# A change to a kernel

A Trainium2 kernel in raw Bass. Each change is traced through the code before it is run; then its result is given, and at the end why.

## The inputs

From the reference program:

~~~python
D_MODEL = 1024
BATCH = 1
SEQ = 256
DEPTH = 2
GRID_W = 64
CTX_LEN = 256
HEAD_DIM = 64
MIX_WIDTH = D_MODEL
A_HEADS = MIX_WIDTH // (2 * HEAD_DIM)
A_WIDTH = A_HEADS * HEAD_DIM
DECAY_LORA = 64
ICLR_LORA = 64
GATE_LORA = 128
B_HEADS = MIX_WIDTH // (2 * HEAD_DIM)
B_KV_HEADS = 2
WINDOW = 128
BLOCK = 128
C_HEADS = MIX_WIDTH // (2 * HEAD_DIM)
NA_KH = 8
NA_KW = 16
NA_QC = 16
NA_KC = 32
D_HEADS = MIX_WIDTH // (2 * HEAD_DIM)
D_KV_HEADS = 2
D_FF = 4 * D_MODEL
ROPE_BASE = 10000.0
NORM_EPS = 1e-6
GN_EPS = 64e-5
NEG_INF = -1e30
ATTN_SCALE = HEAD_DIM ** -0.5
N_EVEN = (DEPTH + 1) // 2
N_ODD = DEPTH // 2
A_IN = 3 * A_WIDTH + 2 * DECAY_LORA + 2 * ICLR_LORA + GATE_LORA
B_IN = (B_HEADS + 2 * B_KV_HEADS) * HEAD_DIM
C_IN = 3 * C_HEADS * HEAD_DIM
D_IN = (D_HEADS + 2 * D_KV_HEADS) * HEAD_DIM
EVEN_IN = A_IN + B_IN
ODD_IN = C_IN + D_IN
DEPTH_2 = 1
NSA_HEADS = 8
NSA_KV_GROUPS = 2
NSA_GROUP = NSA_HEADS // NSA_KV_GROUPS
NSA_HEAD_DIM = 64
ROPE_THETA = 500000.0
def setup_inputs(seed=0):
    out = dict(first_inputs(seed))
    for name, value in second_inputs(seed + 1).items():
        if name != "x":
            out[name + "_2"] = value
    return out
def setup_inputs(seed=0):
    import zlib
    import numpy as np
    out = dict(_drawn_inputs(seed))
    spreads = {}
    factors = {'a_w2': 8.0,
     'a_a0': 4.377,
     'a_gn_w': 3.195,
     'a_gn_b': 6.48,
     'b_sink': 8.0,
     'd_q_gain': 8.0,
     'd_k_gain': 8.0,
     'norm_mix_w_2': 4.207,
     'cmp_pe_k_2': 64.0,
     'cmp_pe_v_2': 64.0,
     'ret_gn_w_2': 8.0,
     'norm_ffn_w_2': 13.117,
     'ffn_conv_b_2': 26.881,
     'norm_final_w_2': 7.788,
     'c_rpb': 3.006}
    for name, (base, spread) in spreads.items():
        noise = np.random.default_rng([zlib.crc32(name.encode()), seed]).standard_normal(out[name].shape)
        drawn = base * np.exp(spread * noise) if base else spread * noise
        out[name] = jnp.asarray(drawn.astype(out[name].dtype))
    for name, factor in factors.items():
        out[name] = (out[name] * factor).astype(out[name].dtype)
    return out
~~~

## The kernel

This version passes the check below. Parts that the changes do not touch are left out, as marked.

~~~python
def program(nc, I, C, out):
    import math
    import concourse.bass as bass
    from concourse import mybir
    from contextlib import ExitStack
    F32, F32R = mybir.dt.float32, mybir.dt.float32r
    ALU = mybir.AluOpType
    ACT = mybir.ActivationFunctionType
    AX = mybir.AxisListType
    MUL, ADD, SUB, MAX = ALU.mult, ALU.add, ALU.subtract, ALU.max
    ctx = ExitStack()
    AREA = 53200
    WIN = []
    with ExitStack() as under:
        for i in range(AREA // 2048):
            WIN.append(under.enter_context(nc.sbuf_tensor(f"window{i}", [128, 2048], F32R)))
    arena = ctx.enter_context(nc.sbuf_tensor("arena", [128, AREA], F32))
    banks = [ctx.enter_context(nc.psum_tensor(f"bank{i}", [128, 512], F32)) for i in range(8)]
    class Op:
        def __init__(self, fn, waits, compute):
            self.fn, self.waits, self.compute, self.marked, self.value = fn, waits, compute, False, 0
    class Queue:
        def __init__(self, name, chain):
            self.name, self.chain, self.ops, self.tail, self.owed = name, chain, [], None, []
            self.sem = ctx.enter_context(nc.semaphore("s_" + name))
        def add(self, fn, after=(), compute=True, place=None):
            waits = [t for t in after if t is not None]
            if place is None:
                waits += self.owed
                self.owed = []
            for t in waits:
                if t[0] != "dma":
                    t[1].marked = True
            op = Op(fn, waits, compute)
            if place is None:
                self.ops.append(op)
            else:
                self.ops.insert(self.ops.index(place) + 1, op)
            if compute and (place is None or place is self.tail):
                self.tail = op
            return (self, op)
        def last(self):
            return None if self.tail is None else (self, self.tail)
    PE, VE, SC, GP, SP = Queue("pe", False), Queue("ve", True), Queue("sc", True), Queue("gp", True), Queue("sp", False)
    ENG = [PE, VE, SC, GP]
    def done():
        return [q.last() for q in ENG if q.last() is not None]
    def barrier():
        t = done()
        for q in ENG:
            q.owed = [x for x in t if x[0] is not q] + q.owed
    n_sem = [0]
    def new_sem():
        n_sem[0] += 1
        return ctx.enter_context(nc.semaphore(f"s_d{n_sem[0]}"))
    def load(q, pairs, after=()):
        s = new_sem()
        for i, (dst, src) in enumerate(pairs):
            q.add(lambda e, dst=dst, src=src: e.dma_start(dst, src).then_inc(s, 16) and None,
                  after if i == 0 else (), compute=False)
        return ("dma", s, 16 * len(pairs))
    top = [0]
    def sb(*shape):
        n = 1
        for x in shape:
            n *= x
        a = arena[:, top[0]:top[0] + n]
        top[0] += n
        assert top[0] <= AREA, top[0]
        if len(shape) == 2:
            a = a.rearrange("p (a b) -> p a b", a=shape[0])
        elif len(shape) == 3:
            a = a.rearrange("p (a b c) -> p a b c", a=shape[0], b=shape[1])
        return a
    def sb_aligned(*shape):
        top[0] = (top[0] + 2047) // 2048 * 2048
        return sb(*shape)
    def rr(a, dt=None):
        c = a.offset % AREA
        span = sum((n - 1) * step for step, n in list(a.ap)[1:])
        assert c // 2048 == (c + span) // 2048 < len(WIN), (c, span)
        w = WIN[c // 2048][:, :]
        if dt is not None:
            w = w.bitcast(dt)
        ap = [list(x) for x in a.ap]
        ap[0][0] = w.ap[0][0]
        return bass.AP(tensor=w.tensor, offset=(a.offset // AREA) * 2048 + c % 2048, ap=ap)
    class Pair:
        def __init__(self, hi, lo):
            self.hi, self.lo = hi, lo
    idle = [(b, ()) for b in banks]
    def take():
        assert idle, "no bank"
        return idle.pop(0)
    def give(b, *t):
        idle.append((b, t))
    def mm(o, l, r, start=True, stop=True, after=(), skip=False):
        return PE.add(lambda e: e.matmul(o, l, r, start=start, stop=stop, skip_group_check=skip), after)
    def tr(o, i, idn, after=()):
        return PE.add(lambda e: e.transpose(o, i, idn), after)
    def act(o, i, f, after=(), **k):
        return SC.add(lambda e: e.activation(o, i, f, **k), after)
    def tt(o, a, b, op, after=(), q=VE):
        return q.add(lambda e: e.tensor_tensor(o, a, b, op), after)
    def ts(o, a, s1, s2, op0, op1=None, after=(), q=VE):
        if op1 is None:
            return q.add(lambda e: e.tensor_scalar(o, a, s1, None, op0), after)
        return q.add(lambda e: e.tensor_scalar(o, a, s1, s2, op0, op1), after)
    def stt(o, a, s, b, op0, op1, after=(), q=VE):
        return q.add(lambda e: e.scalar_tensor_tensor(out=o, in0=a, scalar=s, in1=b, op0=op0, op1=op1), after)
    def cp(o, i, after=(), q=VE):
        if q is SC:
            return act(o, i, ACT.Copy, after)
        return q.add(lambda e: e.tensor_copy(o, i), after)
    def recip(o, i, after=()):
        return VE.add(lambda e: e.reciprocal(o, i), after)
    def rmax(o, i, after=()):
        return VE.add(lambda e: e.tensor_reduce(o, i, AX.X, MAX), after)
    def zero(o, after=(), q=GP, v=0.0):
        return q.add(lambda e: e.memset(o, v), after)
    flip = [0]
    def ev(o, i, after=()):
        flip[0] ^= 1
        return cp(o, i, after, SC if flip[0] else VE)
    def split(raw, hi, lo, after, q=None):
        t = act(rr(hi), raw, ACT.Copy, after)
        return tt(rr(lo), raw, rr(hi, F32), SUB, [t], q=q or VE)
    xt_at = top[0]
    XT, XH = sb(8, 512), sb(8, 512)
    X = Pair(XH, XT)
    NSLOT = 4
    RING = [sb(2048) for _ in range(NSLOT)]
    ring_top = top[0]
    HIGH = [sb(2048) for _ in range(3)]
    high_top = top[0]
    h_at = top[0]
    H = sb(4, 1024)
    gb_at = top[0]
    GB = sb(2, 1024)
    VC = sb(512)
    MOD = [sb(48, 2), sb(48, 2)]
    DER = sb(4, 8, 2)
    SV = sb(8, 32)
# ... lines 144 to 150 left out
    ring_free = [()] * NSLOT
    ring_at = [0]
    live = list(range(NSLOT))
    class Slot:
        pass
    def wload(parts):
        s = live[ring_at[0] % len(live)]
        ring_at[0] += 1
        for i, (dst, src) in enumerate(parts(RING[s])):
            SP.add(lambda e, dst=dst, src=src, s=s: e.dma_start(dst, src).then_inc(ring_sem[s], 16) and None,
                   ring_free[s] if i == 0 else (), compute=False)
            ring_n[s] += 16
        w = Slot()
        w.i, w.ap, w.tok, w.high = s, RING[s], ("dma", ring_sem[s], ring_n[s]), None
        return w
    def wfree(w, t):
        ring_free[w.i] = (t,)
        if w.high is not None:
            high_free[w.high] = (t,)
    high_free, high_at = [()] * 3, [0]
    early = [None]
    def part_ways(w, n):
        i = high_at[0] % 3
        high_at[0] += 1
        raw, hi = w.ap[:, 0:n], HIGH[i][:, 0:n]
        sc, ve = early[0] or (None, None)
        t = SC.add(lambda e: e.activation(rr(hi), raw, ACT.Copy), [w.tok, *high_free[i]], place=sc)
        t = VE.add(lambda e: e.tensor_tensor(rr(raw), raw, rr(hi, F32), SUB), [t], place=ve)
        early[0] = (SC.ops[-1], VE.ops[-1])
        w.high, w.tok = i, t
        return hi
    def cols(W, c0, n, k0=0, nk=8, whole=False):
        src = W[k0 * 128:(k0 + nk) * 128, c0:c0 + n].rearrange("(k p) f -> p k f", p=128)
        w = wload(lambda r: [(r[:, 0:nk * n].rearrange("p (k f) -> p k f", k=nk), src)])
        w.v = w.ap[:, 0:nk * n].rearrange("p (k f) -> p k f", k=nk)
        if whole:
            early[0] = (SC.ops[-1], VE.ops[-1]) if VE.ops else None
        else:
            w.v = Pair(part_ways(w, nk * n).rearrange("p (k f) -> p k f", k=nk), w.v)
        w.nk = nk
        return w
    def cols_of(W, pieces, nk=8):
        tot = sum(n for _, n in pieces)
        def parts(r):
            v = r[:, 0:nk * tot].rearrange("p (k f) -> p k f", k=nk)
            at, res = 0, []
            for c0, n in pieces:
                res.append((v[:, :, at:at + n], W[0:nk * 128, c0:c0 + n].rearrange("(k p) f -> p k f", p=128)))
                at += n
            return res
# ... lines 201 to 205 left out
    def mm3(o, l, r, start, stop, after=()):
        mm(o, rr(l[0]), rr(r[0]), start, False, after)
        mm(o, rr(l[0]), rr(r[1]), False, False)
        return mm(o, rr(l[1]), rr(r[0]), False, stop)
    def fm(w, f0, x, n, after=()):
        b, free = take()
        for k in range(w.nk):
            t = mm3(b[:, 0:n], [a[:, k, f0:f0 + 128] for a in (w.v.hi, w.v.lo)], [a[:, k, 0:n] for a in (x.hi, x.lo)],
                    k == 0, k == w.nk - 1, [w.tok, *free, *after] if k == 0 else ())
        return b, t
    def tm(w, f0, nf, x, tok, after=()):
        b, free = take()
        s = slice(tok * 128, tok * 128 + 128)
        for k in range(w.nk):
            t = mm3(b[:, 0:nf], [a[:, k, s] for a in (x.hi, x.lo)], [a[:, k, f0:f0 + nf] for a in (w.v.hi, w.v.lo)],
                    k == 0, k == w.nk - 1, [w.tok, *free, *after] if k == 0 else ())
        return b, t
    def by_tokens(w, f0, x, ntok, tmp):
        b, t = fm(w, f0, x, ntok * 128)
        t = cp(tmp[:, 0:ntok * 128], b[:, 0:ntok * 128], [t], SC)
        give(b, t)
        b, free = take()
        for k in range(ntok):
            t = tr(b[:, k * 128:k * 128 + 128], tmp[:, k * 128:k * 128 + 128], ident, [t, *free] if k == 0 else ())
        return b, t
    t_id = load(SC, [(ident, C["ident"]), (bones, C["bones"]), (sel, C["sel"])])
    def load_h(after=()):
        return load(SC, [(H[:, 0:2, :], I["x"][0].rearrange("(t p) d -> p t d", p=128)),
                         (H[:, 2:4, :], I["ctx"][0].rearrange("(t p) d -> p t d", p=128))], after)
    t_h = load_h()
    mark = top[0]
    VR = [sb(128) for _ in range(4)]
    place, row, pairs = {}, 0, []
    def vec(name, ap):
        nonlocal row
        n = ap.shape[0]
        place[name] = (row, n)
        done_ = 0
        while done_ < n:
            m = min(n - done_, 128 - row % 128)
            pairs.append((VR[row // 128][row % 128:row % 128 + m, :], ap[done_:done_ + m, :]))
            row += m
            done_ += m
    def rows(ap):
        return ap.rearrange("(n q) -> n q", q=128)
# ... lines 251 to 274 left out
    b, free = take()
# ... lines 276 to 279 left out
    give(b, t)
    def col(name, j=0, n=1):
        r = place[name][0]
        return VC[:, r + j:r + j + n]
# ... lines 284 to 286 left out
    top[0] = mark
    def modulation(i, f0=0, f1=24):
        for s in range(f0, f1):
            w = cols(I["w_ada"][i], s * 256, 256, whole=True)
            b, free = take()
            for k in range(8):
                q = 32 * (k % 4)
                t = mm(b[q:q + 32, 0:256], SV[:, k, :], w.v[:, k, :], k < 4, k >= 4, [w.tok, t_sv, *free] if k == 0 else ())
            wfree(w, t)
            r = arow[s % 2]
            t = cp(r, b[:, 0:256], [t, arow_free[s % 2]], SC)
            give(b, t)
            b, free = take()
            for f in range(2):
                t = mm(b[:, 2 * f:2 * f + 2], r[:, f * 128:f * 128 + 128], sel, after=[t, t_id, *free])
            arow_free[s % 2] = t
            bias = col("b_ada" + str(i), 2 * s, 2).unsqueeze(2).to_broadcast([128, 2, 2])
            t = tt(MOD[i][:, 2 * s:2 * s + 2, :], b[:, 0:4].rearrange("p (a s) -> p a s", s=2), bias, ADD, [t])
            give(b, t)
            yield t
    def run(*gens):
        gens = list(gens)
        while gens:
            for g in list(gens):
                if next(g, done) is done:
                    gens.remove(g)
    def gains(i, g, part, d):
        return stt(DER[:, d, :, :], MOD[i][:, part * 8:part * 8 + 8, :], 1.0,
                   col(g + str(i), 0, 8).unsqueeze(2).to_broadcast([128, 8, 2]), ADD, MUL)
    def spread(vecs, dst, after=()):
        for half in range(2):
            b, free = take()
            for j in range(4):
                t = mm(b[:, j * 128:j * 128 + 128], vecs(half * 4 + j).to_broadcast([128, 128]), ident,
                       after=[*after, *free] if j == 0 else ())
            t = ev(dst[:, half * 512:half * 512 + 512], b[:, :], [t])
            give(b, t)
        return t
    def gate_rows(i, g, part, d, streams):
        t = tt(DER[:, d, :, :], MOD[i][:, part * 8:part * 8 + 8, :],
               col(g + str(i), 0, 8).unsqueeze(2).to_broadcast([128, 8, 2]), MUL, done())
        for s in range(streams):
            spread(lambda k: DER[:, d, k, s:s + 1], GB[:, s, :], [t])
        return [SC.last(), VE.last()]
    def rstd_of(x, n, eps, k, junk, after=()):
        a, b_ = tiny[:, 4 * k:4 * k + 1], tiny[:, 4 * k + 1:4 * k + 2]
        t = act(junk, x, ACT.Square, after, accum_out=a)
        t = ts(b_, a, 1.0 / n, eps, MUL, ADD, [t])
        t = act(b_, b_, ACT.Sqrt, [t])
        return recip(tiny[:, 4 * k + 2:4 * k + 3], b_, [t]), tiny[:, 4 * k + 2:4 * k + 3]
# ... lines 337 to 361 left out
    def norm_turn(ntok, gain, shift, after=()):
        m = top[0]
        xn, junk = sb(ntok, 1024), sb(1024)
        for k in range(ntok):
            t, r = rstd_of(H[:, k, :], 1024, 1e-6, k, junk, [*after, *done()] if k == 0 else ())
            t = ts(xn[:, k, :], H[:, k, :], r, None, MUL, None, [t])
        r = turn(xn, ntok, X, gain, shift, [t, *done()])
        barrier()
        top[0] = m
        return r
    def out_proj(parts, x, ntok, O, after, ready=None, add=False):
        for c in range(4):
            bs = [take() for _ in range(ntok)]
# ... lines 375 to 391 left out
    def add_normed(O, ntok, after):
        m = top[0]
        junk = sb(1024)
        for k in range(ntok):
            t, r = rstd_of(O[:, k, :], 1024, 1e-6, k, junk, after if k == 0 else ())
            t = stt(O[:, k, :], O[:, k, :], r, GB[:, 0 if k < 2 else 1, :], MUL, MUL, [t])
            t = tt(H[:, k, :], H[:, k, :], O[:, k, :], ADD, [t])
        top[0] = m
        return t
    def ffn(i, ntok):
# ... lines 402 to 407 left out
        O = sb(ntok, 1024)
        W = I["w_ff2"][i]
# ... lines 410 to 429 left out
    def attend(items, after):
        m = top[0]
        NP, NT = 4, 3
        P = [GB.rearrange("p a b -> p (a b)")[:, i * 512:i * 512 + 512] for i in range(NP)]
        PT = [sb(512) for _ in range(NT)]
# ... lines 435 to 464 left out
        def second(i):
            it = items[i]
            b, free = take()
            for x, (c0, kw, _) in enumerate(it["kts"]):
                t = tr(b[0:kw, x * 128:x * 128 + 128], P[i % NP][:, c0:c0 + kw], ident,
                       [ready[i], *free] if x == 0 else ())
            p_free[i % NP] = (t,)
            nk = len(it["kts"])
            kw = max(k for _, k, _ in it["kts"])
            t = act(PT[i % NT][0:kw, 0:nk * 128], b[0:kw, 0:nk * 128], ACT.Copy, [t, *pt_free[i % NT]])
            give(b, t)
            ready[i] = t
# ... lines 477 to 499 left out
    def rotate(x, n, R, cos, sin, tmp, after, outs=None):
        b, free = take()
        t = mm(b[:, 0:n], R, x, after=[*after, *free])
        t1 = tt(tmp, b[:, 0:n], sin, MUL, [t])
        give(b, t1)
        tt(x, x, cos, MUL)
        for i, o in enumerate(outs or ()):
            s = slice(64 * i, 64 * i + 64)
            t = tt(o[s], x[s], tmp[s], ADD)
        return t if outs else tt(x, x, tmp, ADD)
    def head_sums(x, sq, n, after, scale=None):
        k = {} if scale is None else {"scale": scale}
        t = act(sq, x, ACT.Square, after, **k)
        b, free = take()
        t = mm(b[:, 0:n], bones, sq, after=[t, *free])
        return b, t
# ... lines 516 to 520 left out
    OT = sb_aligned(8, 512)
    m_out = top[0]
    pA = sb(15, 512)
# ... lines 524 to 530 left out
    mu0 = sb(15)
    t_z = zero(qZ, done())
    t_c = load(SC, [(Rx, C["Rax"]), (cosx, C["cosax"]), (sinx, C["sinax"]), (wmask, C["wmask"]),
                    (snk[0:1, :], I["b_sink"])], done())
    tt(mu0, col("a_mu_prev", 0, 15), col("a_mu_next", 0, 15), ADD)
    ts(mu0, mu0, -1.0, 1.0, MUL, ADD)
    W = I["w_in_even"][0]
    first_w = done()
    for j in range(15):
# ... lines 540 to 542 left out
        if j % 2 or j == 14:
            wfree(w, t)
        o = pA[:, j, :].rearrange("p (s t) -> p s t", s=2)
        i = b[:, :].rearrange("p (s t) -> p s t", s=2)
        t = act(pA[:, j, :], b[:, :], ACT.Identity, [t], scale=mu0[:, j:j + 1])
        stt(o[:, :, 1:256], i[:, :, 0:255], col("a_mu_prev", j), o[:, :, 1:256], MUL, ADD, [t])
        t = stt(o[:, :, 0:255], i[:, :, 1:256], col("a_mu_next", j), o[:, :, 0:255], MUL, ADD)
        give(b, t)
    for j in range(4):
# ... lines 552 to 554 left out
        if j % 2:
            wfree(w, t)
        t = ts(qB[:, j, :], b[:, 0:256], 0.125, None, MUL, None, [t, t_z])
        for i in range(2):
            s = slice(64 * i, 64 * i + 64)
            t = ts(qZ[s, 2 * j + i, 256:512], b[s, 256:512], 0.125, None, MUL)
        give(b, t)
    w = cols_of(W, [(2432, 64), (2432, 64), (2496, 64), (2496, 64)])
# ... lines 563 to 572 left out
    b, free = take()
    zero(tiny[0:1, 63:64], done(), VE)
    one = sb(128)
    t = zero(one, (), VE, 1.0)
    t = mm(b[:, 0:8], one[0:1, :], snk[0:1, :], after=[t, t_c, *free])
    snkb = sb(8)
    t = cp(snkb, b[:, 0:8], [t])
    give(b, t)
    m = top[0]
    tmp = sb(256)
    t = [t_c, *done()]
    for j in range(4):
        rotate(qB[:, j, :], 256, Rx, cosx, sinx, tmp, t, [qZ[:, 2 * j + i, 0:256] for i in range(2)])
        t = [VE.last()]
    for g in range(2):
        rotate(kB[:, g, 0:256], 256, Rx, cosx, sinx, tmp, t)
        t = [VE.last()]
    items = []
    for pair in range(4):
# ... lines 592 to 605 left out
                    n=256, mms=[(q, kB[:, g, 256:512], 0, 256)],
                    sink=snkb[:, h:h + 1], po=po, oc=qt * 128, begin=True, end=True,
                    kts=[(k * 128, 128, vB[:, 2 + k, g * 64:g * 64 + 64]) for k in range(2)],
                    open=h % 2 == 0 and qt == 0, close=OT[:, 4 + pair, 256:512] if h % 2 and qt else None))
    attend(items, done())
    barrier()
    top[0] = m_b
    CH0 = math.exp(-0.5)
    NCH = 4
    del live[2:]
    spare = [(xt_at, xt_at + 8192), (ring_top - 4096, high_top), (h_at, h_at + 4096), (gb_at, gb_at + 2048)]
    def sp(*shape):
        n = 1
        for x in shape:
            n *= x
        for i, (a0, a1) in enumerate(spare):
            if a1 - a0 >= n:
                spare[i] = (a0 + n, a1)
                keep, top[0] = top[0], a0
                r = sb(*shape)
                top[0] = keep
                return r
        return sb(*shape)
    sets = []
    for _ in range(4):
        z = Slot()
        z.P, z.Q, z.T, z.TT, z.LT, z.LK, z.MB, z.MK = [sp(NCH, 128) for _ in range(8)]
        zero(z.P, done())
        z.free = [zero(z.Q)]
        sets.append(z)
    ar, be, ka = [sp(2, 512) for _ in range(2)], [sp(512) for _ in range(2)], [sp(512) for _ in range(2)]
    ET, FF, RT = [[sp(8, 128) for _ in range(2)] for _ in range(3)]
    Vbd = sp(8, 128)
    zero(Vbd)
    kb, sg, cu, ex, kk = [sp(512) for _ in range(5)]
    w2s, a2s, g2s, scanm = [sp(512) for _ in range(4)]
    lvl, tri = sp(2, 6, 64), sp(2, 2, 128)
    PC, PN = sp(2, 8), sp(2, 8)
    Zb = sp(2, 2, 128)
    ka1 = sp(4)
    t_c = load(SC, [(w2s, I["a_w2"][0].rearrange("d l c -> (d l) c")), (a2s, I["a_a2"][0].rearrange("d l c -> (d l) c")),
                    (g2s, I["a_g2"][0]), (scanm, C["scanm"]), (lvl, C["lvl"]), (tri, C["tri"])], done())
    ts(ka1, col("a_k_a", 0, 4), -1.0, 1.0, MUL, ADD)
    act(pA[:, 12, :], pA[:, 12, :], ACT.Tanh, done())
    act(pA[:, 14, :], pA[:, 14, :], ACT.Sigmoid)
    c8 = lambda a: a.rearrange("p (c t) -> p c t", t=64)
    v4 = lambda b: b[:, :].rearrange("p (c t) -> p c t", t=128)
    twice = lambda a: a.unsqueeze(2).to_broadcast([128, NCH, 2, 64])
    two = lambda a: a.rearrange("p c (h t) -> p c h t", h=2)
    HV = [(0, 64), (64, 128)]
    def product(l, r, after):
        b, free = take()
        l, r = (x if isinstance(x, list) else [x] for x in (l, r))
        for c in range(NCH):
            for i in range(len(l)):
                t = mm(b[:, c * 128:c * 128 + 128], l[i](c), r[i](c), i == 0, i == len(l) - 1,
                       [*after, *free] if c == 0 and i == 0 else ())
        return b, t
    def turned(src, dst, after):
        b, free = take()
        for c in range(3):
            mm(b[:, c * 128:c * 128 + 128], src[:, c * 64:c * 64 + 128], ident, after=[*after, *free] if c == 0 else ())
        mm(b[0:64, 384:512], src[:, 192:256], ident)
        t = mm(b[64:128, 384:512], src[:, 0:64], ident)
        cp(dst[0:64, :, 0:64], v4(b)[0:64, :, 0:64], [t], SC)
        cp(dst[64:128, 1:4, 64:128], v4(b)[64:128, 0:3, 64:128], (), SC)
        t = cp(dst[64:128, 0, 64:128], v4(b)[64:128, 3, 64:128], (), SC)
        give(b, t)
        return t
    at_ = lambda m: (lambda c: m[:, c, :])
    def unit(z, p, d, half, prepared):
        c0 = half * NCH
        w0, w1 = c0 * 64, c0 * 64 + 256
        arv = ar[d].rearrange("p a (c t) -> p c a t", t=64)[:, c0:c0 + NCH]
        bev, kav, vv = (a[:, c0:c0 + NCH, :] for a in (c8(be[d]), c8(ka[d]), Vbd))
        for h0, h1 in HV:
            cp(z.P[h0:h1, :, h0:h1], bev[h0:h1], [*z.free, *prepared], SC)
            cp(z.Q[h0:h1, :, h0:h1], kav[h0:h1], [*z.free, *prepared], GP)
        dep = [SC.last(), GP.last(), *prepared, *z.free]
        yield
        for src, L, M in ((z.P, z.LT, z.MB), (z.Q, z.LK, z.MK)):
            b, t = product(at_(src), at_(arv), dep)
            tt(two(L), twice(v4(b)[:, :, 0:64]), two(tri[:, d, 0:1, :].to_broadcast([128, NCH, 128])), MUL, [t, t_c])
            t1 = tt(two(M), twice(v4(b)[:, :, 64:128]), two(tri[:, d, 1:2, :].to_broadcast([128, NCH, 128])), MUL)
            give(b, t1)
        yield
        lm = lambda d_, l: lvl[:, d_, l, :].unsqueeze(1).unsqueeze(1).to_broadcast([128, NCH, 2, 64])
        idc = ident.unsqueeze(1).to_broadcast([128, NCH, 128])
        b, free = take()
        for c in range(NCH):
            t = tr(b[:, c * 128:c * 128 + 128], z.LT[:, c, :], ident, [VE.last(), *free] if c == 0 else ())
        tt(two(z.T), two(v4(b)), lm(d, 0), MUL, [t])
        give(b, VE.last())
        tt(z.T, idc, z.T, SUB)
        tt(two(z.TT), two(z.LT), lm(1 - d, 0), MUL)
        t = tt(z.TT, idc, z.TT, SUB)
        yield
        for l in range(1, 6):
            b, t = product(at_(z.LT), at_(z.T), [t])
            t = tt(two(z.P), two(v4(b)), lm(d, l), MUL, [t])
            give(b, t)
            yield
            if l < 5:
                b, t1 = product(at_(z.TT), at_(z.P), [t])
            b2, t2 = product(at_(z.P), at_(z.TT), [t])
            if l < 5:
                t1 = tt(z.T, z.T, v4(b), SUB, [t1])
                give(b, t1)
            t = tt(z.TT, z.TT, v4(b2), SUB, [t2])
            give(b2, t)
            yield
        b, t1 = product(at_(z.LK), at_(vv), [t])
        t1 = cp(z.Q, v4(b), [t1], SC)
        give(b, t1)
        t2 = turned(ar[d][:, 0, w0:w1], z.LT, [t])
        yield
        b, t3 = product(at_(z.TT), at_(z.LT), [t2])
        t3 = act(z.P, v4(b), ACT.Copy, [t3], scale=-1.0)
        give(b, t3)
        b, t4 = product(at_(z.TT), at_(z.Q), [t1])
        t4 = act(z.T, v4(b), ACT.Copy, [t4], scale=-1.0)
        give(b, t4)
        yield
        while chains:
            yield
        b, t = product(at_(z.P), at_(z.MB), [t3])
        t = tt(two(RT[d][:, c0:c0 + NCH, :]), two(v4(b)), twice(arv[:, :, 1, :]), ADD, [t, PE.last()])
        give(b, t)
        turned(be[d][:, w0:w1], z.LK, [t3])
        t5 = turned(ka[d][:, w0:w1], z.TT, [t4])
        yield
        b, t = product(at_(z.P), at_(z.LK), [t5])
        t = tt(ET[d][:, c0:c0 + NCH, :], v4(b), idc, ADD, [t])
        give(b, t)
        b, t = product([at_(z.TT), at_(z.LK)], [at_(vv), at_(z.T)], [t5])
        t = tt(FF[d][:, c0:c0 + NCH, :], v4(b), PN[:, d, c0:c0 + NCH].unsqueeze(2).to_broadcast([128, NCH, 128]), MUL, [t])
        give(b, t)
        b, t = product([at_(vv), at_(z.T)], [at_(z.MK), at_(z.MB)], [t4])
        y = c8(OT[:, p, :])[:, c0:c0 + NCH, :]
        for h0, h1 in HV:
            blk_ = v4(b)[h0:h1, :, h0:h1]
            t = cp(y[h0:h1], blk_, [t]) if d == 0 else tt(y[h0:h1], y[h0:h1], blk_, ADD, [t])
        give(b, t)
        z.free = done()
    def prepare(p):
        r, k, v = pA[:, p, :], pA[:, 4 + p, :], pA[:, 8 + p, :]
        b, t = head_sums(k, sg, 512, done(), col("a_k_k", p))
        t = act(sg, b[:, :], ACT.Sqrt, [t])
        give(b, t)
        ts(sg, sg, 1e-12, None, MAX, None, [t])
        recip(sg, sg)
        stt(kk, k, col("a_k_k", p), sg, MUL, MUL)
        for q in range(2):
            turned(v[:, 256 * q:256 * q + 256], Vbd[:, 4 * q:4 * q + 4, :], done())
        for d in range(2):
            s = slice(64 * d, 64 * d + 64)
            b, free = take()
            t = mm(b[:, :], w2s[s, p * 128:p * 128 + 128], pA[s, 12, :], after=[t_c, *done(), *free])
            t = act(sg, b[:, :], ACT.Sigmoid, [t, VE.last()], bias=col("a_w0", 4 * d + p))
            give(b, t)
            b, free = take()
            t2 = mm(b[:, :], a2s[s, p * 128:p * 128 + 128], pA[s, 13, :], after=free)
            t2 = act(be[d], b[:, :], ACT.Sigmoid, [t2], bias=col("a_a0", 4 * d + p))
            give(b, t2)
            VE.add(lambda e: e.tensor_tensor_scan(cu, scanm, sg, 0.0, MUL, ADD), [t])
            t = act(PC[:, d, :], c8(cu)[:, :, 63], ACT.Exp, [VE.last()], scale=-CH0)
            if d == 0:
                tt(c8(ex), c8(cu)[:, :, 63:64].to_broadcast([128, 8, 64]), c8(cu), SUB)
                tt(cu, ex, sg, ADD, [t])
            else:
                tt(ex, cu, sg, SUB)
            t = act(sg, ex, ACT.Exp, [VE.last()], scale=-CH0)
            act(ex, ex, ACT.Exp, scale=CH0)
            t1 = act(cu, cu, ACT.Exp, scale=CH0)
            ts(ka[d], be[d], col("a_k_a", p), ka1[:, p:p + 1], MUL, ADD, [t2])
            tt(ka[d], ka[d], k, MUL)
            if d == 0:
                cp(kb, ka[d])
            else:
                tt(kb, kb, ka[d], ADD)
            tt(be[d], be[d], kk, MUL)
            tt(be[d], be[d], sg, MUL, [t])
            tt(ka[d], ka[d], sg, MUL)
            tt(ar[d][:, 0, :], cu, kk, MUL, [t1])
            tt(ar[d][:, 1, :], ex, r, MUL)
            if d == 0:
                cp(PN[:, d, 0:7], PC[:, d, 1:8])
                cp(PN[:, d, 7:8], PC[:, d, 0:1])
            else:
                cp(PN[:, d, 1:8], PC[:, d, 0:7])
                cp(PN[:, d, 0:1], PC[:, d, 7:8])
        t = stt(kb, kb, col("a_r_k", p), r, MUL, MUL)
        b, free = take()
        t = mm(b[:, :], bones, kb, after=[t, *free])
        t = tt(k, b[:, :], v, MUL, [t])
        give(b, t)
        return done()
    order = [[4, 5, 6, 7, 0, 1, 2, 3], [7, 6, 5, 4, 3, 2, 1, 0]]
    chains = []
    def chain(p, finished, pn):
        dep = finished
        yacc, tmp = OT[:, p, :], pA[:, p, :]
        z = [FF[d][:, order[d][0], :] for d in range(2)]
        for i in range(1, 8):
            cs = [order[d][i] for d in range(2)]
            if i < 7:
                b, free = take()
                for d in range(2):
                    t = mm(b[:, d * 128:d * 128 + 128], ET[d][:, cs[d], :], z[d], after=[*dep, *free] if d == 0 else ())
                zn = [Zb[:, i % 2, d, :] for d in range(2)]
                for d in range(2):
                    tz = stt(zn[d], b[:, d * 128:d * 128 + 128], pn[:, d, cs[d]:cs[d] + 1], FF[d][:, cs[d], :], MUL, ADD, [t])
                give(b, tz)
            b2, free2 = take()
            for d in range(2):
                t = mm(b2[:, d * 128:d * 128 + 128], z[d], RT[d][:, cs[d], :], after=[*dep, *free2] if d == 0 else ())
            for d in range(2):
                for h0, h1 in HV:
                    y = yacc[h0:h1, cs[d] * 64:cs[d] * 64 + 64]
                    t = tt(y, y, b2[h0:h1, d * 128 + h0:d * 128 + h1], ADD, [t])
            give(b2, t)
            z, dep = zn, [tz]
            yield
        chains.pop(0)
        b, free = take()
        t = mm(b[:, :], bones, yacc, after=[VE.last(), *free])
        t = stt(yacc, b[:, :], -1.0 / 64, yacc, MUL, ADD, [t])
        give(b, t)
        yield
        b, t = head_sums(yacc, tmp, 512, [t])
        t = ts(tmp, b[:, :], 1.0 / 64, 64e-5, MUL, ADD, [t])
        give(b, t)
        t = act(tmp, tmp, ACT.Sqrt, [t])
        yield
        recip(tmp, tmp, [t])
        tt(yacc, yacc, tmp, MUL)
        ts(yacc, yacc, col("a_gn_w", p), col("a_gn_b", p), MUL, ADD)
        tt(yacc, yacc, pA[:, 4 + p, :], ADD)
        b, free = take()
        t = mm(b[:, :], g2s[:, p * 128:p * 128 + 128], pA[:, 14, :], after=free)
        t = tt(yacc, b[:, :], yacc, MUL, [t])
        give(b, t)
    PNs = [sp(2, 8) for _ in range(4)]
    pending = []
    for p in range(4):
        PN = PNs[p]
        ok = prepare(p)
        units = [unit(sets[2 * d + h], p, d, h, ok) for d in range(2) for h in range(2)]
        ada = modulation(0, 8 + 4 * p, 12 + 4 * p) if p < 4 else ()
        run(*pending, *units, ada, modulation(1, 6 * p, 6 * p + 6))
        chains.append(p)
        pending = [chain(p, done(), PN)]
    run(*pending)
    barrier()
    live.extend((2, 3))
    ring_free[2] = ring_free[3] = tuple(done())
    high_free[:] = [tuple(done())] * 3
    early[0] = None
    t_h = load_h(done())
    top[0] = m_out
    OP = Pair(sb_aligned(8, 512), OT)
    early[0] = (SC.ops[-1], VE.ops[-1])
    for k in range(8):
        split(OT[:, k, :], OP.hi[:, k, :], OT[:, k, :], done() if k == 0 else ())
    r = done()
    gate_rows(0, "g_post_mix", 2, 2, 2)
    O = sb(4, 1024)
# ... lines 873 to 879 left out
    OT = sb_aligned(8, 256)
    m_c = top[0]
    Rx, cosx, sinx, cmask, flipm = sb(128), sb(256), sb(256), sb(256), sb(128)
    t_c = load(SC, [(Rx, C["Rax"]), (cosx, C["cosax"]), (sinx, C["sinax"]), (cmask, C["cmask"]), (flipm, C["flip"])], done())
    bias = sb(2, 8, 256)
    rp = I["c_rpb"]
    pairs = []
    for qt in range(2):
        for rq in range(2):
            for h in range(8):
                src = bass.AP(tensor=rp.tensor, offset=rp.offset + (h * 15 + 7 - (2 * qt + rq)) * 31 + 15 - 63,
                              ap=[[1, 64], [31, 4], [1, 64]])
                pairs.append((bias[rq * 64:rq * 64 + 64, qt, h, :].rearrange("p (a b) -> p a b", a=4), src))
    t_b = load(SC, pairs)
    qC, kC, vC = sb(8, 256), sb(4, 512), sb(4, 512)
    PT0 = GB[:, 0, 0:512]
    qD, qZ, kD, vD = sb(4, 256), sb(8, 256), sb(2, 512), sb(4, 128)
    zero(qC, done())
    t_z = zero(qZ)
    W = I["w_in_odd"][0]
    first_w = done()
    for j in range(4):
# ... lines 902 to 906 left out
        for i in range(2):
            s = slice(64 * i, 64 * i + 64)
            t = ts(qC[s, 2 * j + i, :], b[s, 0:256], 0.125, None, MUL, None, [t, t_z])
        give(b, t)
    for j in range(4):
# ... lines 912 to 944 left out
    for qt in range(2):
        tt(bias[:, qt, :, :], bias[:, qt, :, :], cmask.unsqueeze(1).to_broadcast([128, 8, 256]), ADD, [t_c, t_b], q=GP)
    m = top[0]
    tmp, sq = sb(512), sb(512)
# ... lines 949 to 979 left out
    OP = Pair(sb_aligned(8, 256), OT)
# ... lines 981 to 984 left out
    O = sb(2, 1024)
# ... lines 986 to 991 left out
    W = I["w_in_2"][0]
    Z = sb(2, 1024)
# ... lines 994 to 1006 left out
    t_c = load(SC, [(Rn, C["Rnsa"]), (cosn, C["cosnsa"]), (sinn, C["sinnsa"]), (caus, C["caus"]), (cm, C["cmpm"]), (c01, C["cmp01"]),
                    (w2k[:, :, 0:64], I["cmp_w2_k_2"][0].rearrange("(t p) d -> p t d", p=128)),
                    (w2k[:, :, 64:128], I["cmp_w2_k_2"][0].rearrange("(t p) d -> p t d", p=128)),
                    (w2v, I["cmp_w2_v_2"][0].rearrange("(t p) d -> p t d", p=128))], done())
# ... lines 1011 to 1021 left out
    for nm, c0 in (("kc", 512), ("vc", 640), ("ks", 768), ("kw", 1024)):
# ... lines 1023 to 1060 left out
        b, free = take()
# ... lines 1062 to 1069 left out
        b, free = take()
# ... lines 1071 to 1074 left out
        b, free = take()
# ... lines 1076 to 1102 left out
    attend(items, done())
    def branch(Wb, x, nk, g0, add, after):
        for c in range(4):
            bs = [take() for _ in range(2)]
# ... lines 1107 to 1129 left out
    t_c = load(SC, [(Rr, C["Rret"]), (cosr, C["cosret"]), (sinr, C["sinret"]), (dec, C["dec"])], done())
    spread(lambda k: col("ret_gn_w_2", k), gw, done())
    qr, kr, vr, gr = sb(4, 256), sb(4, 256), sb(2, 1024), sb(2, 1024)
    for dst, c0, sc in ((qr, 1304, 1.0), (kr, 1816, 128 ** -0.5)):
# ... lines 1134 to 1141 left out
    for dst, c0, f in ((vr, 2328, ACT.Copy), (gr, 3352, ACT.Silu)):
# ... lines 1143 to 1154 left out
    ST = [sb(384) for _ in range(2)]
# ... lines 1156 to 1159 left out
        b, free = take()
# ... lines 1161 to 1202 left out
    U = [sb(256) for _ in range(3)]
    u_free, ready = [()] * 3, []
    W = I["w_ffn_up_2"][0]
# ... lines 1206 to 1225 left out
    W = I["w_ffn_down_2"][0]
    O = sb(2, 1024)
# ... lines 1228 to 1250 left out
    def emit(q_, e):
        seen = {}
        for op in q_.ops:
# ... lines 1254 to 1261 left out
            if op.fn is not None:
                ins = op.fn(e)
                if op.marked:
                    ins.then_inc(q_.sem, 1)
    block = ctx.enter_context(nc.Block())
    block.sync(lambda e: emit(SP, e))
    block.scalar(lambda e: emit(SC, e))
    block.gpsimd(lambda e: emit(GP, e))
    block.vector(lambda e: emit(VE, e))
    block.tensor(lambda e: emit(PE, e))
    ctx.close()
def tables():
    import numpy as np
# ... lines 1275 to 1277 left out
    T = {"ident": np.eye(128), "bones": np.kron(np.eye(2), np.ones((64, 64)))}
    def rot(n, half, width):
        m = np.zeros((128, 128))
        for base in range(0, 128, width):
            for i in range(half):
                m[base + half + i, base + i] = -1.0
                m[base + i, base + half + i] = 1.0
        return m
# ... lines 1286 to 1305 left out
    NEG = f(-1e30)
# ... lines 1307 to 1315 left out
    ce = np.arange(16)[None, None, :] * 16 + 31
    ok = ce <= q
    T["cmpm"], T["cmp01"] = np.where(ok, 0, NEG), ok.astype(f)
    T["scanm"] = np.broadcast_to((np.arange(512) % 64 != 0), (128, 512))
    i, j = (p % 64)[:, None], np.arange(64)[None, :]
    L = np.zeros((128, 2, 6, 64))
# ... lines 1322 to 1338 left out
_INS = ["x", "c", "ctx", "c_ctx", "w_ada", "b_ada", "g_pre_mix", "g_post_mix", "g_pre_ff", "g_post_ff", "w_in_even",
        "w_in_odd", "w_out", "w_ff1", "w_ff2", "a_mu_prev", "a_mu_next", "a_w0", "a_w2", "a_a0", "a_a2", "a_g2", "a_k_k",
        "a_k_a", "a_r_k", "a_gn_w", "a_gn_b", "b_sink", "c_rpb", "d_q_gain", "d_k_gain", "norm_mix_w_2", "w_in_2",
        "cmp_pe_k_2", "cmp_w1_k_2", "cmp_w2_k_2", "cmp_pe_v_2", "cmp_w1_v_2", "cmp_w2_v_2", "w_nsa_branch_2",
        "ret_gn_w_2", "w_ret_branch_2", "w_mix_out_2", "norm_ffn_w_2", "w_ffn_up_2", "ffn_conv_w_2",
        "ffn_conv_b_2", "w_ffn_down_2", "norm_final_w_2"]
def kernel(**inputs):
    import numpy as np
    import concourse.bacc as bacc
    from concourse import mybir
    from concourse.bass_utils import run_bass_kernel_spmd as run
    nc = bacc.Bacc("TRN2", target_bir_lowering=False, num_devices=1)
    arrays, I, C = {}, {}, {}
    for name in _INS:
        a = np.ascontiguousarray(inputs[name])
        arrays["in_" + name] = a
        I[name] = nc.dram_tensor("in_" + name, a.shape, mybir.dt.float32, kind="ExternalInput").ap()
    for name, a in tables().items():
        arrays["t_" + name] = a
        C[name] = nc.dram_tensor("t_" + name, a.shape, mybir.dt.float32, kind="ExternalInput").ap()
    out = nc.dram_tensor("out_0", (1, 256, 1024), mybir.dt.float32, kind="ExternalOutput").ap()
    program(nc, I, C, out)
    r = run(nc, [arrays], core_ids=[0])
    return r.results[0]["out_0"]
~~~

## The check

Each version is built for the chip and then run in the instruction-level simulator with its race detector on. The run must end, and the outputs must be finite and agree with the reference within bounds. A version can fail by a data race, a semaphore race, a deadlock, NaN or inf, wrong values, a read of memory that it has not written, or a refusal by the build. The simulator fills memory that was never written with NaN and refuses most reads of bytes that still belong to an earlier tile.

## Change 1, to the kernel above

~~~diff
--- before.py
+++ after.py
@@ -15,6 +15,7 @@
         for i in range(AREA // 2048):
             WIN.append(under.enter_context(nc.sbuf_tensor(f"window{i}", [128, 2048], F32R)))
     arena = ctx.enter_context(nc.sbuf_tensor("arena", [128, AREA], F32))
+    extra = ctx.enter_context(nc.sbuf_tensor("extra", [128, 3584], F32))
     banks = [ctx.enter_context(nc.psum_tensor(f"bank{i}", [128, 512], F32)) for i in range(8)]
     class Op:
         def __init__(self, fn, waits, compute):
@@ -612,8 +613,8 @@
     top[0] = m_b
     CH0 = math.exp(-0.5)
     NCH = 4
-    del live[2:]
-    spare = [(xt_at, xt_at + 8192), (ring_top - 4096, high_top), (h_at, h_at + 4096), (gb_at, gb_at + 2048)]
+    del live[1:]
+    spare = [(xt_at, xt_at + 8192), (ring_top - 6144, high_top), (h_at, h_at + 4096), (gb_at, gb_at + 2048)]
     def sp(*shape):
         n = 1
         for x in shape:
@@ -633,14 +634,18 @@
         zero(z.P, done())
         z.free = [zero(z.Q)]
         sets.append(z)
-    ar, be, ka = [sp(2, 512) for _ in range(2)], [sp(512) for _ in range(2)], [sp(512) for _ in range(2)]
+    wide = [extra[:, i * 1024:i * 1024 + 1024] for i in range(3)]
+    AR = [[sp(2, 512) for _ in range(2)], [a.rearrange("p (a b) -> p a b", a=2) for a in wide[0:2]]]
+    BE = [[sp(512) for _ in range(2)], [wide[2][:, 0:512], wide[2][:, 512:1024]]]
+    KA = [[sp(512) for _ in range(2)] for _ in range(2)]
     ET, FF, RT = [[sp(8, 128) for _ in range(2)] for _ in range(3)]
-    Vbd = sp(8, 128)
-    zero(Vbd)
+    VB = [sp(8, 128) for _ in range(2)]
+    for a in VB:
+        zero(a)
     kb, sg, cu, ex, kk = [sp(512) for _ in range(5)]
     w2s, a2s, g2s, scanm = [sp(512) for _ in range(4)]
     lvl, tri = sp(2, 6, 64), sp(2, 2, 128)
-    PC, PN = sp(2, 8), sp(2, 8)
+    PC = sp(2, 8)
     Zb = sp(2, 2, 128)
     ka1 = sp(4)
     t_c = load(SC, [(w2s, I["a_w2"][0].rearrange("d l c -> (d l) c")), (a2s, I["a_a2"][0].rearrange("d l c -> (d l) c")),
@@ -674,6 +679,7 @@
         return t
     at_ = lambda m: (lambda c: m[:, c, :])
     def unit(z, p, d, half, prepared):
+        ar, be, ka, Vbd, PN = AR[p % 2], BE[p % 2], KA[p % 2], VB[p % 2], PNs[p]
         c0 = half * NCH
         w0, w1 = c0 * 64, c0 * 64 + 256
         arv = ar[d].rearrange("p a (c t) -> p c a t", t=64)[:, c0:c0 + NCH]
@@ -729,7 +735,7 @@
         while chains:
             yield
         b, t = product(at_(z.P), at_(z.MB), [t3])
-        t = tt(two(RT[d][:, c0:c0 + NCH, :]), two(v4(b)), twice(arv[:, :, 1, :]), ADD, [t, PE.last()])
+        t = tt(two(RT[d][:, c0:c0 + NCH, :]), two(v4(b)), twice(arv[:, :, 1, :]), ADD, [t, *chain_read])
         give(b, t)
         turned(be[d][:, w0:w1], z.LK, [t3])
         t5 = turned(ka[d][:, w0:w1], z.TT, [t4])
@@ -746,35 +752,41 @@
             blk_ = v4(b)[h0:h1, :, h0:h1]
             t = cp(y[h0:h1], blk_, [t]) if d == 0 else tt(y[h0:h1], y[h0:h1], blk_, ADD, [t])
         give(b, t)
-        z.free = done()
-    def prepare(p):
+        z.free = [t]
+    def prepare(p, free_):
+        ar, be, ka, Vbd, PN = AR[p % 2], BE[p % 2], KA[p % 2], VB[p % 2], PNs[p]
         r, k, v = pA[:, p, :], pA[:, 4 + p, :], pA[:, 8 + p, :]
-        b, t = head_sums(k, sg, 512, done(), col("a_k_k", p))
-        t = act(sg, b[:, :], ACT.Sqrt, [t])
-        give(b, t)
-        ts(sg, sg, 1e-12, None, MAX, None, [t])
-        recip(sg, sg)
-        stt(kk, k, col("a_k_k", p), sg, MUL, MUL)
+        b, t = head_sums(k, sg, 512, [*free_, *sg_read], col("a_k_k", p))
+        yield
+        t = ts(sg, b[:, :], 1e-24, None, MAX, None, [t])
+        give(b, t)
+        t = act(sg, sg, ACT.Sqrt, [t])
+        yield
+        recip(sg, sg, [t])
+        tv = stt(kk, k, col("a_k_k", p), sg, MUL, MUL)
         for q in range(2):
-            turned(v[:, 256 * q:256 * q + 256], Vbd[:, 4 * q:4 * q + 4, :], done())
+            turned(v[:, 256 * q:256 * q + 256], Vbd[:, 4 * q:4 * q + 4, :], free_)
+            yield
         for d in range(2):
             s = slice(64 * d, 64 * d + 64)
             b, free = take()
-            t = mm(b[:, :], w2s[s, p * 128:p * 128 + 128], pA[s, 12, :], after=[t_c, *done(), *free])
-            t = act(sg, b[:, :], ACT.Sigmoid, [t, VE.last()], bias=col("a_w0", 4 * d + p))
+            t = mm(b[:, :], w2s[s, p * 128:p * 128 + 128], pA[s, 12, :], after=[t_c, *free_, *free])
+            t = act(sg, b[:, :], ACT.Sigmoid, [t, tv], bias=col("a_w0", 4 * d + p))
             give(b, t)
             b, free = take()
             t2 = mm(b[:, :], a2s[s, p * 128:p * 128 + 128], pA[s, 13, :], after=free)
             t2 = act(be[d], b[:, :], ACT.Sigmoid, [t2], bias=col("a_a0", 4 * d + p))
             give(b, t2)
-            VE.add(lambda e: e.tensor_tensor_scan(cu, scanm, sg, 0.0, MUL, ADD), [t])
-            t = act(PC[:, d, :], c8(cu)[:, :, 63], ACT.Exp, [VE.last()], scale=-CH0)
+            yield
+            tv = VE.add(lambda e: e.tensor_tensor_scan(cu, scanm, sg, 0.0, MUL, ADD), [t])
+            t = act(PC[:, d, :], c8(cu)[:, :, 63], ACT.Exp, [tv], scale=-CH0)
             if d == 0:
                 tt(c8(ex), c8(cu)[:, :, 63:64].to_broadcast([128, 8, 64]), c8(cu), SUB)
-                tt(cu, ex, sg, ADD, [t])
+                tv = tt(cu, ex, sg, ADD, [t])
             else:
-                tt(ex, cu, sg, SUB)
-            t = act(sg, ex, ACT.Exp, [VE.last()], scale=-CH0)
+                tv = tt(ex, cu, sg, SUB)
+            yield
+            t = act(sg, ex, ACT.Exp, [tv], scale=-CH0)
             act(ex, ex, ACT.Exp, scale=CH0)
             t1 = act(cu, cu, ACT.Exp, scale=CH0)
             ts(ka[d], be[d], col("a_k_a", p), ka1[:, p:p + 1], MUL, ADD, [t2])
@@ -783,9 +795,11 @@
                 cp(kb, ka[d])
             else:
                 tt(kb, kb, ka[d], ADD)
+            yield
             tt(be[d], be[d], kk, MUL)
             tt(be[d], be[d], sg, MUL, [t])
-            tt(ka[d], ka[d], sg, MUL)
+            tv = tt(ka[d], ka[d], sg, MUL)
+            yield
             tt(ar[d][:, 0, :], cu, kk, MUL, [t1])
             tt(ar[d][:, 1, :], ex, r, MUL)
             if d == 0:
@@ -794,12 +808,14 @@
             else:
                 cp(PN[:, d, 1:8], PC[:, d, 0:7])
                 cp(PN[:, d, 0:1], PC[:, d, 7:8])
+            yield
         t = stt(kb, kb, col("a_r_k", p), r, MUL, MUL)
         b, free = take()
         t = mm(b[:, :], bones, kb, after=[t, *free])
         t = tt(k, b[:, :], v, MUL, [t])
         give(b, t)
-        return done()
+        sg_read[:] = [t]
+        prepared[p] = done()
     order = [[4, 5, 6, 7, 0, 1, 2, 3], [7, 6, 5, 4, 3, 2, 1, 0]]
     chains = []
     def chain(p, finished, pn):
@@ -819,6 +835,7 @@
             b2, free2 = take()
             for d in range(2):
                 t = mm(b2[:, d * 128:d * 128 + 128], z[d], RT[d][:, cs[d], :], after=[*dep, *free2] if d == 0 else ())
+            chain_read[:] = [t]
             for d in range(2):
                 for h0, h1 in HV:
                     y = yacc[h0:h1, cs[d] * 64:cs[d] * 64 + 64]
@@ -846,19 +863,27 @@
         t = tt(yacc, b[:, :], yacc, MUL, [t])
         give(b, t)
     PNs = [sp(2, 8) for _ in range(4)]
-    pending = []
+    sg_read, chain_read, prepared, pending = [], [], {}, []
+    start = done()
+    run(prepare(0, start), modulation(0, 8, 12))
+    left = iter([(0, i) for i in range(12, 24)] + [(1, i) for i in range(24)])
+    def conditions(n):
+        for i, f in [x for _, x in zip(range(n), left)]:
+            for t in modulation(i, f, f + 1):
+                yield
+                yield
     for p in range(4):
-        PN = PNs[p]
-        ok = prepare(p)
+        ok = prepared[p]
         units = [unit(sets[2 * d + h], p, d, h, ok) for d in range(2) for h in range(2)]
-        ada = modulation(0, 8 + 4 * p, 12 + 4 * p) if p < 4 else ()
-        run(*pending, *units, ada, modulation(1, 6 * p, 6 * p + 6))
+        more = [prepare(p + 1, [*start, *ok, *([] if p == 0 else ended)])] if p < 3 else []
+        run(*pending, *units, *more, conditions(9))
         chains.append(p)
-        pending = [chain(p, done(), PN)]
+        ended = done()
+        pending = [chain(p, ended, PNs[p])]
     run(*pending)
     barrier()
-    live.extend((2, 3))
-    ring_free[2] = ring_free[3] = tuple(done())
+    live.extend((1, 2, 3))
+    ring_free[1:] = [tuple(done())] * 3
     high_free[:] = [tuple(done())] * 3
     early[0] = None
     t_h = load_h(done())
@@ -1347,7 +1372,7 @@
     import concourse.bacc as bacc
     from concourse import mybir
     from concourse.bass_utils import run_bass_kernel_spmd as run
-    nc = bacc.Bacc("TRN2", target_bir_lowering=False, num_devices=1)
+    nc = bacc.Bacc("TRN2", target_bir_lowering=False, num_devices=1, dynamic_dma_scratch_size=1024)
     arrays, I, C = {}, {}, {}
     for name in _INS:
         a = np.ascontiguousarray(inputs[name])
~~~

### Trace

1. The hunks in order.
 - `extra` [128, 3584] F32 is added after `arena`.
 - `del live[1:]` leaves ring slot 0, and the ring spare grows to `ring_top - 6144`.
 - `ar`, `be`, `ka`, `Vbd` become parity pairs AR, BE, KA, VB, with AR[1] and BE[1] in `extra`; shared `PN` goes.
 - `unit` binds by `p % 2`; the RT write waits on `chain_read`; `z.free = [t]`.
 - `prepare` becomes a generator with narrower waits, and the clamp comes before the square root.
 - `chain` records `chain_read`.
 - The driver overlaps prepare(p+1) with the units of p and spreads modulation through `conditions(9)`.
 - Slots 1 to 3 return at the end, and `dynamic_dma_scratch_size=1024` is passed.

2. Space per partition. `arena` is 53200*4 = 212800 bytes and `extra` is 14336, so 227136. With 1024 of scratch the total is 228160, against 229376 active by the Trainium skill's SBUF page. The old sum was 212800 + 16384 = 229184. The new one fits with a little over 1,000 to spare. The windows are released before `arena` is allocated. `wide` uses 3072 of 3584 columns. The printed DMAs go out on SC and SP, the hardware-generated path, which by the skill's DMA page has no SBUF descriptor ring. The left-out lines may hold others, and cannot be judged.

3. Spare accounting. Regions are 8192 + 12288 + 4096 + 2048 = 26624 columns. The sets take 32*512 = 16384: 8192 in the first region, 8192 in the second, leaving 4096. AR[0] 2048, BE[0] 1024 and two KA pieces fill it. The other KA pieces (1024), both ET and FF[0] fill H. FF[1] and RT[0] fill GB. Spilled to `sb`: 1024 + VB 2048 + 2560 + 2048 + 1280 + 16 + 512 + 4 + 64 = 9556. The old spill was RT 2048 + 1024 + 2560 + 2048 + 1280 + 32 + 512 + 4 + 64 = 9572. The arena top therefore does not rise.

4. Slot 1 becomes scratch: does anything still use it? Weights loaded there were consumed by matmuls, and `barrier()` plus `zero(z.P, done())` order the reuse. `modulation` loads 8*256 = 2048 columns, exactly slot 0. The next DMA waits on `ring_free[0]`, a matmul that waited for the previous DMA, so two loads never share `ring_sem[0]` in flight. At the end `ring_free[1:] = [tuple(done())] * 3` guards the returned slots.

5. First trip. `start = done()` follows both VB zeros, the z zeros, `ka1`, Tanh and Sigmoid. `head_sums(k, sg, ...)` waits on it. The PE sum follows, then `ts(sg, b[:, :], 1e-24, ...)` waits for that matmul, SC's Sqrt waits for VE, and `recip` waits for SC. max(x, 1e-24) then square root equals max(sqrt x, 1e-12), so the value is kept. The bank is held across one yield; `give` names the VE reader. Every other printed generator in this loop returns its banks before yielding, so eight suffice.

6. `sg`, `cu`, `ex` without `VE.last()`. The first Sigmoid waits on `tv`, the `kk` op that last reads sg. For d = 1, `tv` is `tt(ka[d], ka[d], sg, MUL)`, the last sg reader of d = 0. The Exp into sg waits on `tv`, which is `tt(cu, ex, sg, ADD, [t])` or `tt(ex, cu, sg, SUB)`. The d = 0 overwrite of cu waits on the PC activation. `ar` waits on `t1`, the last SC op on cu, and that also covers ex. Ordering inside VE and SC rests on `Queue(..., True)`; `emit`, which should turn that into waits, is partly left out.

7. Next prepare: does it overrun the previous one? `sg_read` is the final VE op on k. It waits for the matmul reading kb, and it follows every VE reader of sg, cu, ex, kk and PC. The SC readers were waited on through `t1`. The new PC write waits on the new scan, which follows the old PN copies. Closed.

8. Parity reuse, p = 1: prepare(2) rewrites AR[0], BE[0], KA[0], VB[0], used by units 0. Its `free_` holds `ended`, captured after that run finished. The GP reads of ka matter most, since KA is rewritten by VE with only `[t2]`. VE reaches it after the `ts` that waits on the PE sum, which waits on the SC square, which waits on `free_`, GP tail included. PE orders Vbd and be likewise. At p = 0 the second set is untouched, and `start` covers the VB zeros. At p = 2, prepare(3) follows the end of units 1. At p = 3 nothing is prepared, and the conditional never evaluates `ended` at p = 0.

9. Are unit inputs ready? `prepared[p] = done()` is recorded as prepare's last act; `run` exhausts it before the next trip reads `prepared[p]`. In `unit`, the parameter of that name is the token list. `PNs[p]` is filled by the same prepare and is distinct from the one the chain holds.

10. `z.free = [t]` replaces done(). The VE op t waits for the last product on PE; by the skill's TensorE page matmuls complete in program order, so every earlier read of the set is finished. SC's rewrite of z.Q fed a PE product before that, so GP's next write follows it too. The list is read when the next unit body starts, after its update.

11. RT, ET, FF against the chain. `while chains: yield` holds units until the chain issued its last RT matmul, recorded in `chain_read`. The product's own token is a later PE op as well. FF's VE reads precede on VE. With p = 0 the list is empty and no chain exists. The chain overwrites pA[:, p], already consumed by prepare(p), while the overlapped prepare is on p + 2.

12. y accumulation: d = 0 units precede d = 1 in the list with equal yields, so VE copies before adding. Off-diagonal zeros of both VB buffers survive, because `turned` writes diagonal blocks only.

13. Modulation coverage: 8..11 run first, then 12 + 24 = 36 entries at nine per trip. `zip(range(n), left)` stops on the range, losing none. No printed stage in this loop reads MOD. Every wait names an op added earlier, so these printed lines form no cycle.

14. No fault was found. The riskiest access is VE's rewrite of KA[parity] while other units run, closed by `free_` carrying `ended` through head_sums. The remaining doubt is the left-out `emit` and the smaller scratch. The forecast is that it passes.

Verdict before the run: it passes the check (chance of passing: 87 in 100).

### Result

The version passed the check.

## Why change 1 passed

A near version read memory that it had not written, or went out of bounds:

~~~text
RuntimeError: Attempt to read data for sbuf tensor arena (id: 31) accessed memory that's partially uninitialized
~~~

From that version to this one:

~~~diff
--- before.py
+++ after.py
@@ -869,5 +869,5 @@
     left = iter([(0, i) for i in range(12, 24)] + [(1, i) for i in range(24)])
     def conditions(n):
-        for i, f in [x for x, _ in zip(left, range(n))]:
+        for i, f in [x for _, x in zip(range(n), left)]:
             for t in modulation(i, f, f + 1):
                 yield
~~~

The easiest place to break was the modulation feed. One iterator, `left`, holds 12 + 24 = 36 entries and is shared by four calls of `conditions(9)`. `zip` pulls from its first argument first.

With `zip(range(n), left)` the exhausted range ends the loop before `left` is touched, so the calls take 9, 9, 9 and 9, and every slice of `MOD` is written.

The near version wrote `zip(left, range(n))`. Each call that filled up pulled a tenth entry and dropped it. The calls ran 9, 9, 9 and 6, and lost (0, 21), (1, 7) and (1, 17). By `MOD[i][:, 2 * s:2 * s + 2, :]`, columns 42 to 43 of `MOD[0]`, and 14 to 15 and 34 to 35 of `MOD[1]`, then had no writer.

`MOD` lies in `arena`, and consumers such as `gains` and `gate_rows` read eight columns at once. That fits "partially uninitialized". The message names only `arena`; the first read is likely of part 5 of `MOD[0]`, in left-out code. The deciding rule is the order of `zip`'s arguments, from the code; the message confirms the missing writes.

The trace in hindsight. The forecast was right. Step 13 decided it: "`zip(range(n), left)` stops on the range, losing none" is the very line that differs in the near version, and its count of 36 entries at nine per trip recounts correctly.

The sums recount: 228160 of 229376 bytes, 9556 against 9572 spilled columns.

Steps 2 and 6 left doubts on left-out lines: the smaller scratch and `emit`. The pass settles both for the build and the simulator; the chip is not run. Step 14 named the KA rewrite as riskiest; the supplied near-version run shows only the feed's failure.

To carry over. When work is split over several calls that draw from one shared iterator, check which argument `zip` pulls first and count the entries taken and lost per call, then confirm that every slice later read has a writer.
